# A change to a kernel

A Trainium2 kernel in raw Bass. Each change is traced through the code before it is run; then its result is given, and at the end why.

## The inputs

From the reference program:

~~~python
D_MODEL = 2048
BATCH = 1
SEQ = 256
DEPTH = 1
GRID_W = 64
CTX_LEN = 256
D_MIX = D_MODEL
GDN_HEADS = 8
GDN_DK = 128
GDN_DV = 128
GDN_W = GDN_HEADS * GDN_DV
FOURIER_W = D_MIX - GDN_W
FOURIER_GROUPS = 8
FOURIER_GC = FOURIER_W // FOURIER_GROUPS
CONV_K = 5
CHUNK = 64
D_FF = 5632
N_MOD = 9
RMS_EPS = 1e-6
L2_EPS = 1e-6
DT_MIN = 1e-3
DT_MAX = 1e-1
P_IN = 4 * GDN_W + 4 * GDN_HEADS + FOURIER_W
kernel_name = 'hybrid_gdn_fnet_macaron_prefix'
_drawn_inputs = setup_inputs
def setup_inputs(seed: int = 0) -> dict:
    key = jax.random.key(seed)
    ks = jax.random.split(key, 24)
    f32 = jnp.float32
    nrm = lambda kk, shape, fan: jax.random.normal(kk, shape, f32) * (fan ** -0.5)
    gain = lambda kk, shape: 1.0 + 0.02 * jax.random.normal(kk, shape, f32)
    dt = jnp.exp(jax.random.uniform(ks[14], (DEPTH, 2, GDN_HEADS), f32, math.log(DT_MIN), math.log(DT_MAX)))
    return {
        'x': jax.random.normal(ks[0], (BATCH, SEQ, D_MODEL), f32),
        'c': jax.random.normal(ks[1], (BATCH, D_MODEL), f32),
        'ctx': jax.random.normal(ks[2], (BATCH, CTX_LEN, D_MODEL), f32),
        'c_ctx': jax.random.normal(ks[3], (D_MODEL,), f32),
        'w_mod': 0.5 * nrm(ks[4], (DEPTH, D_MODEL, N_MOD * D_MODEL), D_MODEL),
        'b_mod': 0.02 * jax.random.normal(ks[5], (DEPTH, N_MOD * D_MODEL), f32),
        'g_pre': gain(ks[6], (DEPTH, 3, D_MODEL)),
        'g_post': gain(ks[7], (DEPTH, 3, D_MODEL)),
        'w1_gate': nrm(ks[8], (DEPTH, D_MODEL, D_FF), D_MODEL),
        'w1_up': nrm(ks[9], (DEPTH, D_MODEL, D_FF), D_MODEL),
        'w1_down': nrm(ks[10], (DEPTH, D_FF, D_MODEL), D_FF),
        'w_in': nrm(ks[11], (DEPTH, D_MODEL, P_IN), D_MODEL),
        'conv_w': nrm(ks[12], (DEPTH, CONV_K, 3 * GDN_W), CONV_K),
        'a_log': jnp.log(jax.random.uniform(ks[13], (DEPTH, 2, GDN_HEADS), f32, 1.0, 16.0)),
        'dt_bias': dt + jnp.log(-jnp.expm1(-dt)),
        'g_onorm': gain(ks[15], (DEPTH, GDN_DV)),
        'w_out': nrm(ks[16], (DEPTH, D_MIX, D_MODEL), D_MIX),
        'w2_gate': nrm(ks[17], (DEPTH, D_MODEL, D_FF), D_MODEL),
        'w2_up': nrm(ks[18], (DEPTH, D_MODEL, D_FF), D_MODEL),
        'w2_down': nrm(ks[19], (DEPTH, D_FF, D_MODEL), D_FF),
    }
def setup_inputs(seed=0):
    import zlib
    import numpy as np
    out = dict(_drawn_inputs(seed))
    spreads = {}
    factors = {'c_ctx': 3.379, 'g_pre': 5.954, 'g_post': 7.649, 'g_onorm': 8.0}
    for name, (base, spread) in spreads.items():
        noise = np.random.default_rng([zlib.crc32(name.encode()), seed]).standard_normal(out[name].shape)
        drawn = base * np.exp(spread * noise) if base else spread * noise
        out[name] = __import__('jax').numpy.asarray(drawn.astype(out[name].dtype))
    for name, factor in factors.items():
        out[name] = (out[name] * factor).astype(out[name].dtype)
    return out
~~~

## The kernel

This version passes the check below. Parts that the changes do not touch are left out, as marked.

~~~python
from contextlib import ExitStack
import numpy as np
import concourse.bass as bass
from concourse import mybir
F32 = mybir.dt.float32
F32R = mybir.dt.float32r
ALU = mybir.AluOpType
ACT = mybir.ActivationFunctionType
ds = bass.ds
P = 128
D = 2048
KT = D // P
CTX = 256
SEQ = 256
TOK = CTX + SEQ
DFF = 5632
HEADS = 8
# ... lines 18 to 21 left out
CHUNK = 64
STEPS = TOK // CHUNK
LSTEPS = SEQ // CHUNK
# ... lines 25 to 38 left out
class Segment:
    def __init__(self, before, iters, pattern):
# ... lines 41 to 43 left out
        self.at = [n for n, c in enumerate(pattern) if c == "w"]
        self.mods = [n for n, c in enumerate(pattern) if c == "m"]
# ... lines 46 to 49 left out
S_Q = Segment(S_KV, 2, PAT_IN)
S_Z = Segment(S_Q, 2, PAT_IN)
S_F = Segment(S_Z, 2, PAT_IN)
S_AB = Segment(S_F, 1, "w")
# ... lines 54 to 61 stand in the diff
    m, i = np.meshgrid(np.arange(P), np.arange(P), indexing="ij")
    same = m // CHUNK == i // CHUNK
    fwd = m < CHUNK
    incl = same & np.where(fwd, m <= i, m >= i)
    strict = same & np.where(fwd, m > i, m < i)
# ... lines 67 to 74 stand in the diff
    pc = 2 * np.pi * np.outer(c, c) / P
    pt = 2 * np.pi * (np.outer(t, t) % SEQ) / SEQ
    scale = 1.0 / np.sqrt(SEQ * P)
    cos_t = (np.cos(pt) * scale).reshape(2, P, SEQ).transpose(1, 0, 2).reshape(P, 2 * SEQ)
    sin_t = (-np.sin(pt) * scale).reshape(2, P, SEQ).transpose(1, 0, 2).reshape(P, 2 * SEQ)
    c2 = np.concatenate([x.astype(np.float64) for x in masks] + [np.cos(pc), np.sin(pc), cos_t, sin_t], 1)
    return c1, c2.astype(np.float32)
def build_layer(nc, x, c, ctx, c_ctx, w_mod, b_mod, g_pre, g_post, w1_gate, w1_up, w1_down, w_in, conv_w,
                a_log, dt_bias, g_onorm, w_out, w2_gate, w2_up, w2_down, const1, const2, out):
    with ExitStack() as es:
# ... lines 85 to 88 left out
        R_PARTS = R_RAW + 32768
        R_TMP = R_PARTS + 32768
# ... lines 91 to 93 left out
        def sb(name, shape, offset, dt=F32):
            size = int(np.prod(shape[1:])) * 4
            assert offset % 32 == 0 and offset + size <= R_END, name
            return nc.alloc_sbuf_tensor_at(name, shape, dt, offset=offset)
        class Bump:
            def __init__(self, at, end):
                self.at, self.end = at, end
            def __call__(self, name, shape, dt=F32):
# ... lines 102 to 135 left out
        convT = cb("convT", [P, 3 * HEADS, TAPS])
# ... lines 137 to 145 left out
        strict_b = cb("strict_b", [P, STEPS, CHUNK])
        o_out = cb("o_out", [P, SEQ])
        qh = cb("qh", [P, P])
        ident, ones = c1[:, 0:P], c1[:, P:2 * P]
# ... lines 150 to 159 stand in the diff
        sc_b = ra("sc_b", [P, N_HSC, STEPS])
        r_k = ra("r_k", [P, STEPS])
        r_2 = ra("r_2", [P, STEPS + LSTEPS])
        taps = ra("taps", [P, 3, TAPS])
        rp = Bump(R_PARTS, R_TMP)
        kc = rp("kc", [P, TOK])
        vc = rp("vc", [P, TOK])
        qc = rp("qc", [P, SEQ])
        kp = rp("kp", [P, STEPS, P])
        vp = rp("vp", [P, STEPS, P])
        qp = rp("qp", [P, LSTEPS, P])
# ... lines 171 to 180 stand in the diff
        pT = rx("pT", [P, LSTEPS, CHUNK])
        wT = rx("wT", [P, STEPS, P])
        vt = rx("vt", [P, STEPS, P])
        u_buf = rx("u_buf", [P, 2, P])
        st = rx("st", [P, 2, P])
        o_buf = rx("o_buf", [P, LSTEPS, P])
        f_in = rx("f_in", [P, SEQ])
        f_mid = rx("f_mid", [P, 2, 2 * P])
# ... lines 189 to 203 stand in the diff
        HALVES = (slice(0, CHUNK), slice(CHUNK, P))
        def flat(ap):
            return ap.rearrange("p a b -> p (a b)")
        def grp(ap, g):
# ... lines 208 to 213 stand in the diff
        vec_in, c1_in, x_re, c2_in, out_sem = sem("vec_in"), sem("c1_in"), sem("x_re"), sem("c2_in"), sem("out_sem")
        x_landed = [sem(f"x_landed{n}") for n in range(4)]
        raw_landed = [sem(f"raw_landed{n}") for n in range(RAW_SLOTS)]
        raw_free = [sem(f"raw_free{n}") for n in range(RAW_SLOTS)]
# ... lines 218 to 232 left out
        def chunk_src(w, rows, r0, n_rows, col, n_cols):
            return w[0].rearrange("(k p) n -> p k n", p=P)[:, ds(r0, n_rows), ds(col, n_cols)]
        mod_half, scaled_ctx = sem("mod_half"), sem("scaled_ctx")
        PER = {
# ... lines 237 to 245 stand in the diff
            "oss_eps": 1, "oss_root": 1, "oss_inv": 1, "z_ok": 1, "o_n1": 1, "o_n2": 1, "o_hi": 1, "o_lo": 1,
        }
        hs = {k: sem(k) for k in PER}
# ... lines 249 to 252 left out
        class Head:
            def __init__(self, eng, h):
                self.eng, self.h = eng, h
            def wait(self, name, n=None):
                self.eng.wait_ge(hs[name], self.h * PER[name] + (PER[name] if n is None else n))
            def last(self, *names):
                if isinstance(self.h, int) and self.h == 0:
                    return
                for name in names:
                    self.eng.wait_ge(hs[name], self.h * PER[name])
# ... lines 263 to 269 stand in the diff
        tb = Bump(R_RAW + 4 * (C2_COLS + N_SC * HEADS * STEPS), R_PARTS)
        ab_x, ab_abs, ab_e, ab_ln, ab_w, ab_r, ab_b, ab_g = (tb(n, [32, TOK]) for n in (
            "ab_x", "ab_abs", "ab_e", "ab_ln", "ab_w", "ab_r", "ab_b", "ab_g"))
        ab_pair = sb("ab_pair", [32, 2, STEPS, P], R_PARTS)
        block = es.enter_context(nc.Block())
        @block.sync
        def _(sp):
            def load(seg, i, n, src):
# ... lines 278 to 281 left out
                k = src.shape[1] if len(src.shape) == 3 else 1
# ... lines 283 to 286 left out
            def load_round(seg, i, g, mod_row_idx, gate, up, down):
                src = []
                for half in range(2):
                    for w in (gate, up):
                        for kh in range(2):
                            src.append(chunk_src(w, D, 8 * kh, 8, g * GROUP + 256 * half, 256))
                for nb in range(4):
                    src.append(chunk_src(down, DFF, g * GT, GT, 512 * nb, 512))
                for j, n in enumerate(seg.at):
# ... lines 296 to 323 left out
            sp.wait_ge(hs["o_lo"], HEADS)
            with sp.Fori(0, S_OUT.iters) as i:
                load_pairs(S_OUT, i, w_out, 0)
            with sp.Fori(0, S_F2.iters) as i:
# ... lines 328 to 334 left out
        def _(pool):
# ... lines 336 to 346 left out
            def step(ha, hb, hc):
                if ha is not None:
                    a = Head(pool, ha)
                    a.wait("coef_r2")
                    a.last("n_ok")
                    for g in range(2):
# ... lines 353 to 367 stand in the diff
            act.wait_ge(A["ab_x"], 1)
            nc.scalar.activation(ab_abs[:], ab_x[:], ACT.Abs).then_inc(A["ab_abs"], 1)
            act.wait_ge(A["ab_abs"], 1)
# ... lines 371 to 378 left out
            def center(c):
                c.wait("taps_ok")
                c.last("kp_ok", "vp_ok", "qp_ok")
                for n, (dst, src) in enumerate(((kc, kv[:, ds(c.h, 1), :]), (vc, kv[:, ds(c.h + HEADS, 1), :]),
                                                (qc, qzf[:, ds(c.h, 1), :]))):
                    tap = (1, 2, 0)[n]
                    nc.scalar.activation(dst[:], flat(src), ACT.Copy, scale=taps[:, tap, 2:3])\
                        .then_inc(hs["center"], 1)
            def silu_pairs(dst, src, name, d):
                if dst is qp:
                    o = dst[:].rearrange("p c (d j) -> p d c j", d=2)[:, d, :, :]
                    i_ = src[:].rearrange("p (c j) -> p c j", j=CHUNK)
                    i_ = i_[:, ::-1, :] if d else i_
                else:
                    o = dst[:].rearrange("p (g c) (d j) -> p g c d j", g=2, d=2)[:, :, :, d, :]
                    i_ = src[:].rearrange("p (g c j) -> p g c j", g=2, j=CHUNK)
# ... lines 395 to 401 left out
            def silu_vq(c):
# ... lines 403 to 411 left out
                nc.scalar.activation(f_in[:], flat(qzf[:, ds(c.h + 2 * HEADS, 1), :]), ACT.Copy)\
                    .then_inc(hs["f_stage"], 1)
            def keep_for_scan(a, b):
# ... lines 415 to 419 left out
                nc.scalar.activation(flat(kd_b[:]), flat(kd[:]), ACT.Copy).then_inc(hs["b_kd"], 1)
                nc.scalar.activation(flat(qp_b[:]), flat(qp[:]), ACT.Copy).then_inc(hs["b_qp"], 1)
                a.wait("p_ok")
                nc.scalar.activation(flat(pT_b[:]), flat(pT[:]), ACT.Copy).then_inc(hs["b_pT"], 1)
# ... lines 424 to 428 left out
                nc.scalar.activation(flat(sc_b[:]), flat(sc[:]), ACT.Copy).then_inc(hs["b_sc"], 1)
            def decays(a):
                a.wait("e_mm", 1)
                nc.scalar.activation(flat(d_mat[:]), ps[:, 3, :], ACT.Exp).then_inc(hs["e_exp"], 1)
                a.wait("e_mm", 2)
                nc.scalar.activation(flat(dT[:]), ps[:, 2, 0:SEQ], ACT.Exp).then_inc(hs["e_exp"], 1)
            def transposed(a):
# ... lines 436 to 445 stand in the diff
                a.last("b_sc")
                nc.scalar.activation(r_k[:], r_2[:, 0:STEPS], ACT.Sqrt).then_inc(hs["ss_root"], 1)
                nc.scalar.activation(sc[:, K_QS, 4:8], r_2[:, STEPS:], ACT.Sqrt, scale=1.0 / P)\
                    .then_inc(hs["ss_root"], 1)
            def y_out(a, lv, g):
# ... lines 451 to 457 stand in the diff
                if t:
                    b.wait("o_ok", t)
                nc.scalar.activation(qh[:], ps[:, 7, P:2 * P], ACT.Copy, scale=sc_b[:, K_GQS, s:s + 1])\
                    .then_inc(hs["qh_ok"], 1)
            def wv_out(a):
                for g in range(2):
                    a.wait("w_mm", g + 1)
                    nc.scalar.activation(flat(grp(wT, g)), ps[:, 2 + g, :], ACT.Copy).then_inc(hs["w_ok"], 1)
                for g in range(2):
                    a.wait("vt_mm", g + 1)
                    nc.scalar.activation(flat(grp(vt, g)), ps[:, g, :], ACT.Copy).then_inc(hs["vt_ok"], 1)
            def step(ha, hb, hc):
                a, b, c = (None if h is None else Head(act, h) for h in (ha, hb, hc))
                if a:
# ... lines 472 to 474 left out
                    nc.scalar.activation(flat(f_mid[:]), ps[:, 1, :], ACT.Copy).then_inc(hs["f_mid_ok"], 1)
# ... lines 476 to 508 left out
        def _(act):
            def split_hi(seg, i, j, b):
# ... lines 511 to 518 left out
                nc.scalar.activation(parts[:, unit % PART_SLOTS, 0, :], raw[:, slot, b * UNIT:(b + 1) * UNIT],
                                     ACT.Copy).then_inc(hi_ready, 1)
            def ffn_round(seg, i, G, N, gpart, mods, last=False):
                ubase = PART_SLOTS + 2 * seg.weight + 24 * i
                for u in range(24):
                    if u in (8, 16):
                        s = u // 8 - 1
                        act.wait_ge(h_ok, 2 * G + s + 2)
                        nc.scalar.activation(gpart[:, 0, 2 * s:2 * s + 2, :], h_f32[:, :, 0:N],
                                             ACT.Copy).then_inc(h_hi, 1)
# ... lines 529 to 538 left out
            def copy_mod_row(seg, i, row):
# ... lines 540 to 542 left out
                nc.scalar.activation(mod_row[:], ps[:, 7, :], ACT.Copy).then_inc(mod_copied, 1)
# ... lines 544 to 576 left out
            for k in range(KT):
                act.wait_ge(v_ok, 2 * k + 2)
                nc.scalar.activation(xn[:, 0, k, :], v_buf[:, k % 2, :], ACT.Copy).then_inc(v_hi, 1)
            act.wait_ge(raw_landed[S_A.pos % RAW_SLOTS], 16 * (S_A.pos // RAW_SLOTS + 1))
            for b in range(2):
                nc.scalar.activation(parts[:, b, 0, :], raw[:, S_A.pos % RAW_SLOTS, b * UNIT:(b + 1) * UNIT],
                                     ACT.Copy).then_inc(hi_ready, 1)
# ... lines 584 to 599 left out
            def pre(r, N, a, dst, keep):
                base = 32 * r + KT
                s0 = 0 if N == TOK else 1
                for k in range(KT):
# ... lines 604 to 606 left out
                    nc.scalar.activation(keep[:, k, :], a[:, k, N - SEQ:N], ACT.Copy).then_inc(kept, 1)
                root(3 + 2 * r, N, rb[:, 0:N])
                row = 3 * (r + 1)
                for k in range(KT):
# ... lines 611 to 618 left out
                    nc.scalar.activation(dst[:, 0, k, :], v_buf[:, k % 2, 0:N], ACT.Copy).then_inc(v_hi, 1)
            def in_pairs(seg, i, N, dst, tile, done):
                ubase = PART_SLOTS + 2 * seg.weight + 8 * i
                for u in range(8):
                    split_hi(seg, i, u // 2 + 1, u % 2)
                    if u % 4 == 3:
                        pr = u // 4
                        act.wait_ge(units_done, ubase + u + 1)
                        nc.scalar.activation(dst[:, ds(tile + 4 * i + 2 * pr, 2), :],
                                             ps[:, 2 * pr:2 * pr + 2, 0:N], ACT.Copy).then_inc(in_copied, 1)
# ... lines 629 to 640 left out
            def split_first(seg):
                for b in range(2):
                    unit = 2 * seg.weight + b
                    act.wait_ge(raw_landed[seg.pos % RAW_SLOTS], 16 * (seg.pos // RAW_SLOTS + 1))
                    nc.scalar.activation(parts[:, unit % PART_SLOTS, 0, :],
                                         raw[:, seg.pos % RAW_SLOTS, b * UNIT:(b + 1) * UNIT],
                                         ACT.Copy).then_inc(hi_ready, 1)
# ... lines 648 to 662 left out
        def mixer_dve(dve, link):
# ... lines 664 to 669 left out
            link(nc.vector.scalar_tensor_tensor(ab_r[:], ab_w[:], -1.0, ab_e[:], ALU.add, ALU.subtract))
            link(nc.vector.reciprocal(ab_g[:], ab_w[:]))
            link(nc.vector.tensor_tensor(ab_r[:], ab_r[:], ab_g[:], ALU.mult))
            dve.wait_ge(A["ab_ln"], 1)
            link(nc.vector.tensor_tensor(ab_r[:], ab_ln[:], ab_r[:], ALU.subtract))
            link(nc.vector.scalar_tensor_tensor(ab_g[:], ab_x[:], 0.0, ab_r[:], ALU.max, ALU.add))
            dve.wait_ge(A["ab_ea"], 1)
            link(nc.vector.tensor_scalar(ab_g[:], ab_g[:], ealog[:, 0:1], -1.0, ALU.mult, ALU.mult))
            dve.wait_ge(A["ab_b"], 1)
            for n, src in enumerate((ab_g, ab_b)):
                d4 = ab_pair[:, n].rearrange("p (g c) (d j) -> p g c d j", g=2, d=2)
                s4 = src[:].rearrange("p (g c j) -> p g c j", g=2, j=CHUNK)
# ... lines 682 to 685 left out
            for n in range(2):
                tr = ps[:, 1 + n, 0:256].rearrange("p (s a h) -> p a h s", a=4, h=HEADS)
                for half in range(2):
                    rows = slice(64 * half, 64 * half + 64)
                    nc.vector.tensor_copy(sc_all[rows, n, :, :], tr[rows, 2 * n + half, :, :])\
                        .then_inc(A["abT_ok"], 1)
            dve.wait_ge(A["gexp"], 1)
            dve.wait_ge(A["abT_ok"], 4)
            nc.vector.tensor_tensor(sc_all[:, K_BG].rearrange("p h s -> p (h s)"),
                                    sc_all[:, K_BETA].rearrange("p h s -> p (h s)"),
# ... lines 696 to 702 stand in the diff
            def take_taps(c):
                c.last("conv", "center")
                nc.vector.tensor_copy(taps[:], convT[:].rearrange("p (q h) t -> p q h t", h=HEADS)
                                      [:, :, ds(c.h, 1), :].rearrange("p q h t -> p q (h t)")).then_inc(hs["taps_ok"], 1)
            def conv(c, n):
# ... lines 708 to 711 left out
                dst, src, tap = ((kc, kv[:, ds(c.h, 1), :], 1), (vc, kv[:, ds(c.h + HEADS, 1), :], 2),
                                 (qc, qzf[:, ds(c.h, 1), :], 0))[t]
                src = flat(src)
# ... lines 715 to 726 left out
                nc.vector.scalar_tensor_tensor(o, s_, taps[:, tap, j:j + 1], o, ALU.mult, ALU.add)\
                    .then_inc(hs["conv"], 1)
            def scalars(a):
                a.last("b_sc", "vb_ok", "kbg_ok", "kd_ok", "sb_ok", "gm_ok", "coef_r")
# ... lines 731 to 733 left out
                a.last("e_mm")
                for g in range(2):
                    nc.vector.tensor_tensor(grp(gm, g), both(P_STRICT), coef(K_G, g, CHUNK), ALU.mult)\
                        .then_inc(hs["gm_ok"], 1)
# ... lines 738 to 744 stand in the diff
                                            PAIR_ID.unsqueeze(1).to_broadcast([P, n, CHUNK]), ALU.mult)\
                        .then_inc(hs["diag_ok"], 1)
                a.wait("diag_ok")
                a.last("ss_root")
                nc.vector.tensor_reduce(r_2[:], diag, axis=mybir.AxisListType.X, op=ALU.add).then_inc(hs["ss_ok"], 1)
# ... lines 750 to 754 left out
                nc.vector.tensor_tensor(sc[:, K_BR2:K_BR2 + 2, :], sc[:, K_BETA:K_BETA + 2, :],
                                        r_2[:, 0:STEPS].unsqueeze(1).to_broadcast([P, 2, STEPS]), ALU.mult)\
                    .then_inc(hs["coef_r2"], 1)
                a.wait("coef_r2")
            def token_k(a, g):
                a.last("b_kd", "w_mm")
                a.wait("kvT", g + 3)
                src = ps[:, 2 + g, :].rearrange("p (s c) -> p s c", s=4)
                nc.vector.tensor_tensor(grp(kd, g), src, coef(K_KD, g, P), ALU.mult).then_inc(hs["kd_ok"], 1)
                nc.vector.tensor_tensor(grp(kbg, g), src, coef(K_BGR2, g, P), ALU.mult).then_inc(hs["kbg_ok"], 1)
            def fnet_out(a):
                a.wait("f_b")
                a.last("f_lo")
                nc.vector.tensor_copy(f_out[:], ps[:, 1, 0:SEQ]).then_inc(hs["f_v"], 1)
            def chunk_half(a):
                a.wait("e_exp", 1)
                a.wait("kk_mm")
                a.last("x_mm")
                nc.vector.tensor_tensor(n_raw, d_mat[:], ps[:, 0, :].rearrange("p (s c) -> p s c", c=CHUNK),
                                        ALU.mult).then_inc(hs["n_half"], 1)
            def chunk_matrix(a):
# ... lines 776 to 802 stand in the diff
                    .then_inc(hs["coef_r"], 1)
                nc.vector.tensor_tensor(sc[:, K_GQS, 4:8], sc[:, K_GAMMA, 4:8], sc[:, K_QS, 4:8], ALU.mult)\
                    .then_inc(hs["coef_r"], 1)
                a.wait("coef_r")
                for g in range(2):
                    a.wait("kvT", 1 + g)
                    src = ps[:, 4 + g, :].rearrange("p (s c) -> p s c", s=4)
                    nc.vector.tensor_tensor(grp(vb, g), src, coef(K_BR, g, P), ALU.mult).then_inc(hs["vb_ok"], 1)
                a.wait("e_exp", 2)
                a.wait("qk_mm")
                a.last("b_pT")
                nc.vector.tensor_tensor(flat(pT[:]), flat(dT[:]), ps[:, 2, SEQ:2 * SEQ], ALU.mult)\
                    .then_inc(hs["p_half"], 1)
                a.wait("p_half")
                nc.vector.tensor_tensor(pT[:], pT[:], both(P_INCL), ALU.mult).then_inc(hs["p_ok"], 1)
                a.wait("f_hi")
                row = flat(xn2[:, 0, ds(a.h + HEADS, 1), :]).bitcast(F32)
# ... lines 820 to 834 stand in the diff
                b.wait("wh_mm", s + 1)
                if s >= 2:
                    b.wait("dh_mm", s - 1)
                if s >= 6:
                    b.wait("pu_mm", s - 5)
                nc.vector.tensor_tensor(u_buf[:, s % 2, :], vt[:, s, :], ps[:, 6, 256:256 + P], ALU.subtract)\
                    .then_inc(hs["u_ok"], 1)
            def scan_state(b, s):
                if s < STEPS - 1:
# ... lines 844 to 849 left out
                    for d in range(2):
                        if d and s >= 4:
                            b.wait("pu_mm", s - 3)
                        nc.vector.scalar_tensor_tensor(st[:, d, :], st[:, d, :],
                                                       sc_b[:, K_LASTF + d, s:s + 1], ps[:, 6 + d, 0:P],
                                                       ALU.mult, ALU.add).then_inc(hs["st_ok"], 1)
                if s >= 4:
# ... lines 857 to 859 left out
                    nc.vector.scalar_tensor_tensor(o_buf[:, t, :], ps[:, 7, 2 * P:3 * P], sc_b[:, K_QS, s:s + 1],
                                                   qh[:], ALU.mult, ALU.add).then_inc(hs["o_ok"], 1)
# ... lines 862 to 866 left out
            def output(b, part):
# ... lines 868 to 876 left out
                nc.vector.scalar_tensor_tensor(o_out[:], ps[:, 7, 256:512], onorm[:, 0:1], r_o[:],
                                               ALU.mult, ALU.mult).then_inc(hs["o_n1"], 1)
# ... lines 879 to 945 left out
        def _(dve):
            own = sem("dve_own")
            own_n = [0]
            def link(ins):
                ins.then_inc(own, 1)
                own_n[0] += 1
                dve.wait_ge(own, own_n[0])
# ... lines 953 to 966 left out
            def ffn_round(seg, i, G, N, gpart, a, mods, last=False):
                ubase = PART_SLOTS + 2 * seg.weight + 24 * i
                for u in range(24):
                    if u in (8, 16):
# ... lines 971 to 974 left out
                        nc.vector.tensor_tensor(h_f32[:, :, 0:N], silu_g[:, :, 0:N], ps[:, up:up + 2, 0:N],
                                                ALU.mult).then_inc(h_ok, 1)
# ... lines 977 to 982 left out
                    if u >= 16 and u % 2:
                        j = (u - 17) // 2
                        for t in range(4):
                            bank = (2, 3, 6, 4)[t]
# ... lines 987 to 994 left out
            def place_mod(row):
                dve.wait_ge(mod_T, row + 1)
                src = ps[:, 5, :].rearrange("p (j c t) -> p t c j", c=4, t=32)
                for s in range(2):
                    ins = nc.vector.tensor_tensor(
# ... lines 1000 to 1012 left out
            nc.vector.tensor_scalar(rstd[:], ssq[:], 1.0 / D, EPS, ALU.mult, ALU.add).then_inc(ms_ok, 1)
# ... lines 1014 to 1027 left out
            for k in range(KT):
# ... lines 1029 to 1032 left out
                for s in range(2):
                    nc.vector.tensor_scalar(v_buf[:, k % 2, s * CTX:(s + 1) * CTX],
                                            ps[:, k % 4, s * CTX:(s + 1) * CTX],
                                            pre_a[:, s, k:k + 1], modT[:, 0, s, k:k + 1],
                                            ALU.mult, ALU.add).then_inc(v_ok, 1)
                dve.wait_ge(v_hi, k + 1)
                nc.vector.tensor_tensor(xn[:, 1, k, :], v_buf[:, k % 2, :], xn[:, 0, k, :].bitcast(F32),
                                        ALU.subtract).then_inc(xn_ok, 1)
# ... lines 1041 to 1048 left out
            def inv_root(n, src, N, total):
                dve.wait_ge(sq_used, total)
                nc.vector.tensor_scalar(rb[:, 0:N], src, 1.0 / D, EPS, ALU.mult, ALU.add).then_inc(ms_ok, 1)
# ... lines 1052 to 1054 left out
            def post(r, N, w, a, resid):
# ... lines 1056 to 1058 left out
                for k in range(KT):
                    for s in range(s0, 2):
                        c0 = (s - s0) * SEQ
                        nc.vector.scalar_tensor_tensor(a[:, k, c0:c0 + SEQ], a[:, k, c0:c0 + SEQ],
                                                       post_g[:, s, k:k + 1], rb[:, c0:c0 + SEQ],
                                                       ALU.mult, ALU.mult).then_inc(gated, 1)
# ... lines 1065 to 1071 left out
            def pre(r, N, a, dst):
# ... lines 1073 to 1075 left out
                def lo(k):
                    dve.wait_ge(v_hi, KT * (r + 1) + k + 1)
                    nc.vector.tensor_tensor(dst[:, 1, k, :], v_buf[:, k % 2, 0:N], dst[:, 0, k, :].bitcast(F32),
                                            ALU.subtract).then_inc(xn_ok, 1)
                dve.wait_ge(kept, KT * (r + 1))
                for k in range(KT):
                    for s in range(s0, 2):
                        c0 = (s - s0) * SEQ
                        ins = nc.vector.scalar_tensor_tensor(a[:, k, c0:c0 + SEQ], a[:, k, c0:c0 + SEQ],
# ... lines 1085 to 1111 left out
        def mixer_pe(pe):
            A = ab_sem
            def mm(o, lhsT, rhs, start=True, stop=True):
                return nc.tensor.matmul(o, lhsT, rhs, start=start, stop=stop)
# ... lines 1116 to 1127 left out
            def inc(ins, name):
                ins.then_inc(hs[name], 1)
            def pair_mm(bank, col, lhsT, rhs, width=CHUNK):
                for rows in HALVES:
                    last = mm(ps[rows, bank, col:col + width], lhsT[rows], rhs[rows])
                return last
# ... lines 1134 to 1147 left out
            def products_k(a):
# ... lines 1149 to 1158 left out
                inc(last, "qq_mm")
            def fnet_channels(a):
                a.wait("f_stage")
                a.wait("diag_ok")
                for t in range(2):
                    last = mm(ps[:, 1, 256 * t:256 * t + 256], f_in[:, P * t:P * t + P], dft_c)
                inc(last, "f_a")
            def fnet_positions(a):
                a.wait("f_mid_ok")
                for n, (f, t) in enumerate(((0, 0), (0, 1), (1, 0), (1, 1))):
                    last = mm(ps[:, 1, 0:SEQ], f_mid[:, t, P * f:P * f + P], dft_t[:, f, t, :], n == 0, n == 3)
                inc(last, "f_b")
            def decay_sums(a):
# ... lines 1172 to 1174 left out
                inc(mm(ps[:, 3, :], INCL, flat(gm[:])), "e_mm")
            def products_q(a):
                a.wait("qp_ok")
                for s in range(LSTEPS):
                    for rows in HALVES:
                        last = mm(ps[rows, 2, SEQ + CHUNK * s:SEQ + CHUNK * s + CHUNK], kp[:, 4 + s, rows],
                                  qp[:, s, rows])
                inc(last, "qk_mm")
                for s in range(LSTEPS):
                    last = pair_mm(2, CHUNK * s, gm[:, 4 + s, :], P_INCL)
# ... lines 1185 to 1231 stand in the diff
                    b.wait("st_ok", 2 * s)
                    b.wait("u_ok", s)
                else:
                    b.wait("w_ok")
# ... lines 1236 to 1238 left out
                mm(ps[0:64, 6, 256:256 + P], wT[:, s, 0:64], st[:, 0, :])
                inc(mm(ps[64:128, 6, 256:256 + P], wT[:, s, 64:128], st[:, 1, :]), "wh_mm")
                if s >= 4:
# ... lines 1242 to 1246 left out
                    mm(ps[0:64, 7, P:2 * P], qp_b[:, t, 0:64], st[:, 0, :])
                    inc(mm(ps[64:128, 7, P:2 * P], qp_b[:, t, 64:128], st[:, 1, :]), "qh_mm")
# ... lines 1249 to 1252 left out
            def scan_write(b, s):
                if s < STEPS - 1:
# ... lines 1255 to 1329 left out
        def _(pe):
            def mm(o, lhsT, rhs, start, stop):
                return nc.tensor.matmul(o, lhsT, rhs, start=start, stop=stop)
# ... lines 1333 to 1366 left out
            def ffn_round(seg, i, G, N, a, hp, mods):
# ... lines 1368 to 1384 left out
                for j in range(8, 12):
                    for b in range(2):
# ... lines 1387 to 1391 left out
                        for t in range(4):
                            bank = (2, 3, 6, 4)[t]
# ... lines 1394 to 1433 left out
            def sum_squares(n0, N):
                for k in range(KT):
                    pe.wait_ge(sq_ok, n0 + k + 1)
                    mm(ps[:, 7, 0:N], ones, sq_buf[:, k % 2, 0:N], k == 0, k == KT - 1).then_inc(sq_used, 1)
# ... lines 1438 to 1441 left out
            for k in range(KT):
# ... lines 1443 to 1447 left out
                if k >= 2:
# ... lines 1449 to 1451 left out
                    mm(ps[:, 7, :], ones, sq_buf[:, k % 2, :], k == 2, False).then_inc(sq_used, 1)
            for k in range(KT, KT + 2):
                pe.wait_ge(sq_ok, KT + k - 1)
                mm(ps[:, 7, :], ones, sq_buf[:, k % 2, :], False, k == KT + 1).then_inc(sq_used, 1)
# ... lines 1456 to 1478 left out
            pe.wait_ge(hs["o_lo"], HEADS)
            pe.wait_ge(hs["f_lo"], HEADS)
# ... lines 1481 to 1519 left out
~~~

## The check

Each version is built for the chip and then run in the instruction-level simulator with its race detector on. The run must end, and the outputs must be finite and agree with the reference within bounds. A version can fail by a data race, a semaphore race, a deadlock, NaN or inf, wrong values, a read of memory that it has not written, or a refusal by the build. The simulator fills memory that was never written with NaN and refuses most reads of bytes that still belong to an earlier tile.

## Change 1, to the kernel above

~~~diff
--- before.py
+++ after.py
@@ -54,8 +54,8 @@
 S_OUT = Segment(S_AB, 4, PAT_IN)
 S_F2 = Segment(S_OUT, ROUNDS - 1, PAT_B)
 S_F2L = Segment(S_F2, 1, PAT_B)
-N_FULL = 11
-N_PAIR = 3
+N_FULL = 4
+N_PAIR = 10
 C2_COLS = N_FULL * P + N_PAIR * CHUNK + 2 * P + 4 * SEQ
 def shape_constants():
     c1 = np.concatenate([np.eye(P), np.ones((P, P))], 1).astype(np.float32)
@@ -67,8 +67,7 @@
     masks = [incl, strict, np.broadcast_to(fwd, (P, P)), np.broadcast_to(~fwd, (P, P))]
     def level(s):
         return strict & (m // (2 * s) == i // (2 * s)) & (m // s != i // s)
-    masks += [level(1), level(1).T] + [level(s).T for s in (2, 4, 8, 16, 32)]
-    small = [np.eye(P), incl, strict]
+    small = [np.eye(P), incl, strict, level(1), level(1).T] + [level(s).T for s in (2, 4, 8, 16, 32)]
     masks += [np.concatenate([x[:CHUNK, :CHUNK], x[CHUNK:, CHUNK:]], 0) for x in small]
     t = np.arange(SEQ)
     c = np.arange(P)
@@ -150,10 +149,10 @@
         ra = Bump(R_RAW, R_PARTS)
         c2 = ra("c2", [P, C2_COLS])
         sc_all = ra("sc_all", [P, N_SC, HEADS, STEPS])
-        g_T = ra("g_T", [P, STEPS, P])
-        g_S = ra("g_S", [P, STEPS, P])
-        g_Y = ra("g_Y", [P, STEPS, P])
-        g_C = ra("g_C", [P, STEPS, P])
+        g_T = ra("g_T", [P, STEPS, CHUNK])
+        g_S = ra("g_S", [P, STEPS, CHUNK])
+        g_Y = ra("g_Y", [P, STEPS, CHUNK])
+        g_C = ra("g_C", [P, 5, STEPS, CHUNK])
         sq_o = ra("sq_o", [P, SEQ])
         r_o = ra("r_o", [P, SEQ])
         sc = ra("sc", [P, N_HSC, STEPS])
@@ -171,10 +170,10 @@
         kbg = rp("kbg", [P, STEPS, P])
         kd = rp("kd", [P, STEPS, P])
         vb = rp("vb", [P, STEPS, P])
-        n_mat = rp("n_mat", [P, STEPS, P])
+        n_mat = rp("n_mat", [P, STEPS, CHUNK])
         f_out = rp("f_out", [P, SEQ])
         rx = Bump(R_XN + 32768, R_ACC)
-        n_T = rx("n_T", [P, STEPS, P])
+        n_T = rx("n_T", [P, STEPS, CHUNK])
         gm = rx("gm", [P, STEPS, CHUNK])
         d_mat = rx("d_mat", [P, STEPS, CHUNK])
         dT = rx("dT", [P, LSTEPS, CHUNK])
@@ -189,15 +188,13 @@
         kd_b = rx("kd_b", [P, STEPS, P])
         pT_b = rx("pT_b", [P, LSTEPS, CHUNK])
         qp_b = rx("qp_b", [P, LSTEPS, P])
-        def flat_front(t, n):
-            return t[:].rearrange("p a b -> p (a b)")[:, 0:n * CHUNK].rearrange("p (a b) -> p a b", b=CHUNK)
         mask = [c2[:, n * P:(n + 1) * P] for n in range(N_FULL)]
-        INCL, STRICT, HALF_F, HALF_B, M1, M1T = mask[:6]
-        LEVEL_T = mask[6:]
+        INCL, STRICT, HALF_F, HALF_B = mask
         pair_mask = [c2[:, N_FULL * P + n * CHUNK:N_FULL * P + (n + 1) * CHUNK] for n in range(N_PAIR)]
-        PAIR_ID, P_INCL, P_STRICT = pair_mask
-        diag = flat_front(n_T, STEPS + LSTEPS)
-        n_raw = flat_front(g_Y, STEPS)
+        PAIR_ID, P_INCL, P_STRICT, M1, M1T = pair_mask[:5]
+        LEVEL_T = pair_mask[5:]
+        diag = g_C[:].rearrange("p l s c -> p (l s) c")[:, 0:STEPS + LSTEPS, :]
+        n_raw = g_Y[:]
         C_DFT = N_FULL * P + N_PAIR * CHUNK
         dft_c = c2[:, C_DFT:C_DFT + 2 * P]
         dft_t = c2[:, C_DFT + 2 * P:].rearrange("p (f t n) -> p f t n", f=2, t=2)
@@ -208,6 +205,12 @@
             return ap[:, 4 * g:4 * g + 4, :]
         def both(m):
             return m.unsqueeze(1).to_broadcast([P, 4, m.shape[1]])
+        def every(m):
+            return m.unsqueeze(1).to_broadcast([P, STEPS, m.shape[1]])
+        def pair_cols(bank, g):
+            return ps[:, bank + g, 0:256]
+        def solved(lv, g):
+            return 2 * lv + g if lv else 1
         ps = es.enter_context(nc.psum_tensor("ps", [P, 8, 512], F32))
         def sem(name):
             return es.enter_context(nc.semaphore(name))
@@ -237,9 +240,9 @@
             "taps_ok": 1, "center": 3, "conv": 20,
             "sc_ok": 1, "gm_ok": 2, "kp_ok": 2, "vp_ok": 2, "qp_ok": 2, "qq_mm": 1, "diag_ok": 2, "ss_ok": 1, "ss_eps": 1,
             "ss_inv": 1, "ss_root": 2, "coef_r2": 1, "coef_r": 2, "sb_ok": 2, "kvT": 4, "kbg_ok": 2, "kd_ok": 2,
-            "vb_ok": 2, "e_mm": 2, "e_exp": 2, "kk_mm": 1, "qk_mm": 1, "n_half": 1, "n_ok": 2, "p_half": 1,
-            "p_ok": 1, "nT_mm": 2, "nT_ok": 2, "ts_half": 4, "t_ok": 10, "s_ok": 12, "c_mask": 10, "y_mm": 10,
-            "y_ok": 10, "x_mm": 10, "w_mm": 2, "vt_mm": 2, "w_ok": 2, "vt_ok": 2,
+            "vb_ok": 2, "e_mm": 2, "e_exp": 2, "kk_mm": 1, "qk_mm": 1, "n_half": 1, "n_ok": 1, "p_half": 1,
+            "p_ok": 1, "nT_mm": 1, "nT_ok": 1, "ts_half": 2, "t_ok": 9, "s_ok": 11, "c_mask": 5, "y_mm": 10,
+            "y_ok": 10, "xt_mm": 8, "x_mm": 10, "w_mm": 2, "vt_mm": 2, "w_ok": 2, "vt_ok": 2,
             "f_stage": 1, "f_a": 1, "f_mid_ok": 1, "f_b": 1, "f_v": 1, "f_hi": 1, "f_lo": 1,
             "b_sc": 1, "b_qp": 1, "b_kd": 1, "b_pT": 1, "st_zero": 1, "wh_mm": 8, "u_ok": 8, "dh_mm": 7,
             "st_ok": 14, "qh_mm": 4, "pu_mm": 4, "qh_ok": 4, "o_ok": 4, "oT_mm": 1, "osq": 1, "oss_mm": 1,
@@ -263,7 +266,7 @@
         def run_heads(eng, step):
             step(None, None, 0)
             step(0, None, 1)
-            with eng.Fori(0, HEADS - 2) as i:
+            for i in range(HEADS - 2):
                 step(i + 1, i, i + 2)
             step(HEADS - 1, HEADS - 2, None)
             step(None, HEADS - 1, None)
@@ -353,15 +356,11 @@
                         nc.gpsimd.tensor_tensor(grp(strict_b, g), both(P_STRICT),
                                                 sc[:, K_BR2, 4 * g:4 * g + 4].unsqueeze(2)
                                                 .to_broadcast([P, 4, CHUNK]), ALU.mult).then_inc(hs["sb_ok"], 1)
+                    a.wait("nT_ok")
+                    a.last("y_mm")
                     for lv in range(5):
-                        for g in range(2):
-                            a.wait("nT_ok", g + 1)
-                            if lv:
-                                a.wait("y_mm", 2 * (lv - 1) + g + 1)
-                            else:
-                                a.last("y_mm")
-                            nc.gpsimd.tensor_tensor(grp(g_C, g), grp(n_T, g), both(LEVEL_T[lv]), ALU.mult)\
-                                .then_inc(hs["c_mask"], 1)
+                        nc.gpsimd.tensor_tensor(g_C[:, lv], n_T[:], every(LEVEL_T[lv]), ALU.mult)\
+                            .then_inc(hs["c_mask"], 1)
             run_heads(pool, step)
         def mixer_act(act):
             A = ab_sem
@@ -436,10 +435,9 @@
                 a.wait("f_v")
                 nc.scalar.activation(flat(xn2[:, 0, ds(a.h + HEADS, 1), :]), f_out[:], ACT.Copy)\
                     .then_inc(hs["f_hi"], 1)
-                for g in range(2):
-                    a.wait("nT_mm", g + 1)
-                    nc.scalar.activation(flat(grp(n_T, g)), ps[:, 3 - 2 * g, :], ACT.Copy)\
-                        .then_inc(hs["nT_ok"], 1)
+                a.wait("nT_mm")
+                a.last("c_mask")
+                nc.scalar.activation(flat(n_T[:]), ps[:, 3, :], ACT.Copy).then_inc(hs["nT_ok"], 1)
             def norms(a):
                 a.wait("ss_inv")
                 a.last("vb_ok")
@@ -451,7 +449,7 @@
                 a.wait("y_mm", 2 * lv + g + 1)
                 if lv:
                     a.wait("x_mm", 2 * (lv - 1) + g + 1)
-                nc.scalar.activation(flat(grp(g_Y, g)), ps[:, g, :], ACT.Copy).then_inc(hs["y_ok"], 1)
+                nc.scalar.activation(flat(grp(g_Y, g)), pair_cols(0, g), ACT.Copy).then_inc(hs["y_ok"], 1)
             def query_state(b, s):
                 t = s - 4
                 b.wait("qh_mm", t + 1)
@@ -696,7 +694,6 @@
                                     sc_all[:, K_GAMMA].rearrange("p h s -> p (h s)"), ALU.mult)\
                 .then_inc(A["ab_bg"], 1)
             dve.wait_ge(A["ab_bg"], 1)
-            link(nc.vector.memset(n_mat[:], 0.0))
             link(nc.vector.memset(sc[:], 0.0))
             def coef(k, g, width):
                 return sc[:, k, 4 * g:4 * g + 4].unsqueeze(2).to_broadcast([P, 4, width])
@@ -738,7 +735,7 @@
             def norms(a):
                 a.wait("kk_mm")
                 a.wait("qq_mm")
-                a.last("c_mask")
+                a.last("y_mm")
                 for bank, n0, n in ((0, 0, STEPS), (1, STEPS, LSTEPS)):
                     nc.vector.tensor_tensor(diag[:, n0:n0 + n, :],
                                             ps[:, bank, 0:CHUNK * n].rearrange("p (s c) -> p s c", c=CHUNK),
@@ -776,27 +773,17 @@
                 a.wait("sb_ok")
                 a.wait("n_half")
                 a.last("nT_mm", "ts_half")
-                for rows in HALVES:
-                    nc.vector.tensor_tensor(n_mat[rows, :, rows], n_raw[rows], strict_b[rows], ALU.mult)\
-                        .then_inc(hs["n_ok"], 1)
+                nc.vector.tensor_tensor(n_mat[:], n_raw, strict_b[:], ALU.mult).then_inc(hs["n_ok"], 1)
                 a.wait("n_ok")
                 a.last("t_ok", "s_ok", "y_mm", "w_mm", "vt_mm")
-                for g in range(2):
-                    nc.vector.tensor_tensor(grp(g_T, g), grp(n_mat, g), both(M1), ALU.mult)\
-                        .then_inc(hs["ts_half"], 1)
+                nc.vector.tensor_tensor(g_T[:], n_mat[:], every(M1), ALU.mult).then_inc(hs["ts_half"], 1)
             def first_level(a):
-                for g in range(2):
-                    a.wait("ts_half", g + 1)
-                    nc.vector.tensor_tensor(grp(g_T, g), both(ident), grp(g_T, g), ALU.subtract)\
-                        .then_inc(hs["t_ok"], 1)
-                for g in range(2):
-                    a.wait("nT_ok", g + 1)
-                    nc.vector.tensor_tensor(grp(g_S, g), grp(n_T, g), both(M1T), ALU.mult)\
-                        .then_inc(hs["ts_half"], 1)
-                for g in range(2):
-                    a.wait("ts_half", g + 3)
-                    nc.vector.tensor_tensor(grp(g_S, g), both(ident), grp(g_S, g), ALU.subtract)\
-                        .then_inc(hs["s_ok"], 1)
+                a.wait("ts_half", 1)
+                nc.vector.tensor_tensor(g_T[:], every(PAIR_ID), g_T[:], ALU.subtract).then_inc(hs["t_ok"], 1)
+                a.wait("nT_ok")
+                nc.vector.tensor_tensor(g_S[:], n_T[:], every(M1T), ALU.mult).then_inc(hs["ts_half"], 1)
+                a.wait("ts_half", 2)
+                nc.vector.tensor_tensor(g_S[:], every(PAIR_ID), g_S[:], ALU.subtract).then_inc(hs["s_ok"], 1)
             def late(a):
                 a.wait("ss_root")
                 nc.vector.tensor_tensor(sc[:, K_BR, :], sc[:, K_BETA, :], r_k[:], ALU.mult)\
@@ -820,15 +807,14 @@
                 nc.vector.tensor_tensor(flat(xn2[:, 1, ds(a.h + HEADS, 1), :]), f_out[:], row, ALU.subtract)\
                     .then_inc(hs["f_lo"], 1)
             def level(a, lv, g):
+                if lv < 4:
+                    a.wait("xt_mm", 2 * lv + g + 1)
+                    a.wait("t_ok", solved(lv, g))
+                    nc.vector.tensor_tensor(flat(grp(g_T, g)), flat(grp(g_T, g)), pair_cols(2, g),
+                                            ALU.subtract).then_inc(hs["t_ok"], 1)
                 a.wait("x_mm", 2 * lv + g + 1)
-                if lv < 4:
-                    a.wait("t_ok", 2 * lv + g + 1)
-                    nc.vector.tensor_tensor(grp(g_T, g), grp(g_T, g),
-                                            ps[:, 2 + g, :].rearrange("p (s c) -> p s c", s=4),
-                                            ALU.subtract).then_inc(hs["t_ok"], 1)
-                a.wait("s_ok", 2 * lv + g + 1)
-                nc.vector.tensor_tensor(grp(g_S, g), grp(g_S, g),
-                                        ps[:, 4 + g, :].rearrange("p (s c) -> p s c", s=4),
+                a.wait("s_ok", solved(lv, g))
+                nc.vector.tensor_tensor(flat(grp(g_S, g)), flat(grp(g_S, g)), pair_cols(4, g),
                                         ALU.subtract).then_inc(hs["s_ok"], 1)
             def scan_u(b, s):
                 b.wait("vt_ok")
@@ -1185,47 +1171,47 @@
                 inc(last, "e_mm")
             def transposed(a):
                 a.wait("e_exp", 1)
-                a.wait("f_v")
                 a.wait("n_ok")
-                for g in range(2):
-                    for s in range(4):
-                        last = mm(ps[:, 3 - 2 * g, P * s:P * s + P], n_mat[:, 4 * g + s, :], ident)
-                    inc(last, "nT_mm")
+                for s in range(STEPS):
+                    last = pair_mm(3, CHUNK * s, n_mat[:, s, :], PAIR_ID)
+                inc(last, "nT_mm")
             def y_level(a, lv, g):
-                a.wait("t_ok", 2 * lv + g + 1)
-                a.wait("c_mask", 2 * lv + g + 1)
+                a.wait("t_ok", solved(lv, g))
+                a.wait("c_mask", lv + 1)
                 if lv:
                     a.wait("y_ok", 2 * (lv - 1) + g + 1)
                 else:
                     a.wait("n_half")
-                    a.wait("nT_ok")
+                    a.wait("f_v")
                 for s in range(4 * g, 4 * g + 4):
-                    last = mm(ps[:, g, P * (s % 4):P * (s % 4) + P], g_C[:, s, :], g_T[:, s, :])
+                    last = pair_mm(g, CHUNK * (s % 4), g_C[:, lv, s, :], g_T[:, s, :])
                 inc(last, "y_mm")
             def x_level(a, lv, g):
                 a.wait("y_ok", 2 * lv + g + 1)
-                a.wait("s_ok", 2 * lv + g + 1)
+                a.wait("s_ok", solved(lv, g))
                 if lv == 0:
                     a.wait("vb_ok", g + 1)
                     a.wait("p_half")
-                    a.wait("nT_ok")
                 if lv < 4:
                     for s in range(4 * g, 4 * g + 4):
-                        mm(ps[:, 2 + g, P * (s % 4):P * (s % 4) + P], g_S[:, s, :], g_Y[:, s, :])
+                        last = pair_mm(2 + g, CHUNK * (s % 4), g_S[:, s, :], g_Y[:, s, :])
+                    inc(last, "xt_mm")
                 for s in range(4 * g, 4 * g + 4):
-                    last = mm(ps[:, 4 + g, P * (s % 4):P * (s % 4) + P], g_Y[:, s, :], g_S[:, s, :])
+                    last = pair_mm(4 + g, CHUNK * (s % 4), g_Y[:, s, :], g_S[:, s, :])
                 inc(last, "x_mm")
             def solve(a):
                 a.wait("s_ok")
-                a.wait("t_ok", 10)
+                a.wait("t_ok")
                 a.wait("y_ok")
                 for g in range(2):
-                    for s in range(4):
-                        last = mm(ps[:, 2 + g, P * s:P * s + P], kbg[:, 4 * g + s, :], g_S[:, 4 * g + s, :])
+                    for s in range(4 * g, 4 * g + 4):
+                        for half, rows in enumerate(HALVES):
+                            o = P * (s % 4) + CHUNK * half
+                            last = mm(ps[:, 2 + g, o:o + CHUNK], kbg[rows, s, :], g_S[rows, s, :])
                     inc(last, "w_mm")
                 for g in range(2):
-                    for s in range(4):
-                        last = mm(ps[:, g, P * s:P * s + P], g_S[:, 4 * g + s, :], vb[:, 4 * g + s, :])
+                    for s in range(4 * g, 4 * g + 4):
+                        last = pair_mm(g, P * (s % 4), g_S[:, s, :], vb[:, s, :], P)
                     inc(last, "vt_mm")
             def scan_read(b, s):
                 if s:
~~~

### Trace

1. Hunks in order.
 - Constants and masks: `N_FULL` 11→4, `N_PAIR` 3→10; the level masks become [128,64] pair masks.
 - `ra`: `g_T`, `g_S`, `g_Y` become [P,8,64]; `g_C` becomes [P,5,8,64]. `n_mat` and `n_T` halve.
 - Views: `diag` moves from `n_T` to `g_C`; `n_raw` is `g_Y`. Helpers `every`, `pair_cols`, `solved` are added.
 - `PER`: new counts for `n_ok`, `nT_mm`, `nT_ok`, `ts_half`, `t_ok`, `s_ok`, `c_mask`; new `xt_mm`.
 - `run_heads`: `Fori` becomes a Python loop.
 - Pool: five whole-head masks into `g_C`, with hoisted waits.
 - ACT: one `n_T` copy from bank 3; 256-column `y_out`.
 - DVE: `n_mat` memset dropped; `norms`, `chunk_matrix`, `first_level` and `level` changed.
 - PE: `transposed`, `y_level`, `x_level` and `solve` use 64-row halves in banks 0 to 5.

2. Masks and space. `masks` holds four full entries and `INCL, STRICT, HALF_F, HALF_B = mask` unpacks four. `small` has 3+2+5 = 10 entries, so `pair_mask[:5]` and five `LEVEL_T` match. C2_COLS = 512+640+256+1024 = 2432, and the concatenation has the same width. In `ra`, three tiles of 2048 B plus `g_C` of 10240 B make 16384 B, equal to the four old 4096 B tiles, while `c2` shrinks by 1792 B. No region grows; 9728 and the sizes of the other changed tiles are multiples of 32.

3. Do the `ab_*` tiles now overlay something live? They start after `sc_all`, eight of 2048 B, again exactly covering `g_T` to `g_C`. DVE takes the ACT results through the `ab_*` waits, and DVE waits `abT_ok` 4 after the pair data went through PE. The first head writes come after that, and Pool's come after `coef_r2`. Closed.

4. Unrolling. Head numbers are now the ints 0 to 7. `wait` yields h·PER + n, and `last` returns only at h = 0, which occurs once per role. `ds(c.h, 1)` already took ints in the peeled steps. The printed lines hold nothing that needs a loop register.

5. Semaphore counts per head. `n_ok` 1, `nT_mm` 1, `nT_ok` 1. `ts_half`: one in `chunk_matrix`, one in `first_level`, 2. `t_ok`: 1 + 4 levels × 2 = 9. `s_ok`: 1 + 10 = 11. `c_mask` 5. `xt_mm`: 4×2 = 8. `x_mm` 10. All equal `PER`, so head h waits from the right base.

6. Is `solved` off by one? After `first_level` the count is 1. Level 0 gives 2 (g=0) and 3 (g=1); level lv gives 2lv+g+2. A level lv reader needs level lv−1 of its own group: 2(lv−1)+g+2 = 2lv+g, which is `solved`. For lv=0 it is 1. At lv=4, g=1 it is 9, which is all of `t_ok` and the ninth `s_ok`. Correct, given the ascending level order that the old counts also encoded.

7. `n_mat`, `n_T` and zeros. The memset goes, but `nc.vector.tensor_tensor(n_mat[:], n_raw, strict_b[:], ALU.mult)` now writes every element, so no off-diagonal half is left unwritten. `transposed` puts 8×64 = 512 columns in bank 3, after `e_exp` 1 read that bank. `pair_mm` gives n^T in each half.

8. ACT overwriting `n_T` of head h−1: Pool's read is covered by `a.last("c_mask")`. DVE's M1T read is ordered otherwise: `a.last("nT_mm", "ts_half")` precedes `n_mat`, then `n_ok`, `nT_mm`, and only then ACT. Both readers are finished.

9. `diag` in `g_C` (768 of 2560 elements). DVE writes it after `a.last("y_mm")`, and PE waited `c_mask` before `y_mm`, so old writes and reads are over. Pool's new masks wait `coef_r2`, which uses `r_2` reduced from `diag`; hence the reduction is done. Can Pool's fifth mask overtake a reader? `a.last("y_mm")` requires all ten of the previous head. Closed. The rearrange merges l stride 512 with s stride 64 over 8, so it is a legal single step.

10. `n_raw` on `g_Y`: DVE writes after `a.last("x_mm")`, and `xt_mm` precedes it in PE order. ACT's first `g_Y` write needs `y_mm`, which needs `t_ok`, `ts_half` and `n_ok`; the read is complete.

11. Bank reuse. y writes bank g: bank 0 needs `n_half`, bank 1 needs fnet's copy, and the moved `a.wait("f_v")` is in `y_level` at lv 0. x writes banks 2 and 3: `p_half` covers bank 2. Does bank 3 lose its guard with the dropped `nT_ok`? `y_ok` ← `y_mm` ← `c_mask` ← `nT_ok` supplies it. Banks 4 and 5 have `vb_ok`.

12. The early `xt_mm` inside a level. At lv=0, g=0, PE issues four pairs to bank 2 (`xt_mm` 1), then four to bank 4 (`x_mm` 1). DVE reads bank 2 while PE writes bank 4, a different bank. It updates `g_T`; PE's remaining x matmuls read only `g_Y` and `g_S`. `g_S` is written only after `x_mm`. The middle trip lv=2, g=1 waits `xt_mm` 6, `t_ok` 5, `x_mm` 6, `s_ok` 5. At lv=1, PE rewrites bank 2 only after `y_ok` 3, whose `y_mm` needed `t_ok` 2, hence after DVE's read. The last trip, lv=4, g=1, has no `xt_mm` and waits `x_mm` 10. No hazard.

13. Arithmetic. `g_C` as lhsT gives (N∘L)T. `g_S` against `g_Y` gives T(N∘L)T, and the swapped product gives its transpose. All factors are block diagonal by 64, so halves suffice, and each half's masks are its own diagonal block.

14. `solve`. `vt`: `g_S[rows]` transposed against `vb[rows]` gives 64 by 128 at the half's partitions. `w`: `kbg[rows]` transposed against `g_S[rows]` gives 128 by 64 at column P·(s%4)+64·half; s=5, half 1 is column 192 of bank 3. Each is a single start/stop matmul into its own columns, so clearing written-bits loses no sum. All of bank 2+g is written before `wv_out` copies it.

15. Is the `w` write pair a bank conflict? Rows 0:64 and 64:128 are different row tiles, and both write all 128 partitions of one bank. The Trainium skill's PSUM page says such writes from different row tiles can collide in one bank and quadrant, at disjoint columns too, and that software must order them. Nothing here does. `pair_mm` differs: its halves land in different quadrants. On silicon this is a real exposure. Whether the simulator models two in-order matmuls of one engine as concurrent is not settled by the printed lines, and `scan_write`, the nearest old use of halves, is left out. The numbers are right either way in program order.

16. Deadlock. Pool waits `nT_ok` once, then finishes all five masks without waiting on this head's y. PE's `f_v` wait moved later, and ACT's new wait concerns the previous head. No cycle appears.

17. Forecast. Counts, values, space and cross-engine orders all close. The riskiest new access is `diag` in `g_C`, closed by `a.last("y_mm")` and Pool's `coef_r2`. The one remaining exposure is the two-row-tile write of `w` into one bank, which would count as a bank conflict if the checker modelled it. A pass is the likelier outcome.

Verdict before the run: it passes the check (chance of passing: 77 in 100).

### Result

The version failed with a data race.

~~~text
PsumBankConflict: PSUM bank conflict (core 0): PE WRITE(ps) and the earlier PE WRITE(ps) both use PSUM bank 2, partitions 0-31, and nothing orders them: the earlier instruction is PE instruction #9422 and engine PE is only synchronized with PE instructions through #9421. PSUM collision: two Tensor Engine matmuls from different row tiles (stationary operands at SBUF partitions 0 and 64, tiling mode 64x128) write the same PSUM bank quadrant (partitions 0-127 and 0-127) without ordering. The PE array runs different row tiles of one tiling mode concurrently; on trn2 this is NRT error 1004 (PSUM_COLLISION) at 4 or more fp32 columns per matmul and silently wrong sums at 1-2 columns.
Prior Instruction I-10140 :  PE Matmult wait:S[y_ok]>=10 out=[dt.float32@ps_set+1024:[[4096, 128], [1, 64]]] in=[dt.float32@g_S_92_set:[[512, 64], [1, 64]], dt.float32@kbg_108_set:[[1024, 64], [1, 128]]] start_tensor_calc=True stop_tensor_calc=True tile_size=(64, 128) tile_position=(0, 0) 
Current Instruction I-10141 :  PE Matmult out=[dt.float32@ps_set+1088:[[4096, 128], [1, 64]]] in=[dt.float32@g_S_92_set+32768:[[512, 64], [1, 64]], dt.float32@kbg_108_set+65536:[[1024, 64], [1, 128]]] start_tensor_calc=True stop_tensor_calc=True tile_size=(64, 128) tile_position=(64, 0) 
~~~

## Trying a fix

Step 15 found this: I-10140 and I-10141 are the `w` matmuls for s=0, row tiles 0 and 64, at byte offsets 1024 and 1088 of `ps` as printed, both in bank 2 over partitions 0-127. Each half needs its own bank; `wv_out` must gather the halves.

~~~diff
--- before.py
+++ after.py
@@ -459,7 +459,8 @@
                     .then_inc(hs["qh_ok"], 1)
             def wv_out(a):
-                for g in range(2):
-                    a.wait("w_mm", g + 1)
-                    nc.scalar.activation(flat(grp(wT, g)), ps[:, 2 + g, :], ACT.Copy).then_inc(hs["w_ok"], 1)
+                for half, rows in enumerate(HALVES):
+                    a.wait("w_mm", half + 1)
+                    nc.scalar.activation(wT[:, :, rows], ps[:, 2 + half, :].rearrange("p (s c) -> p s c", c=CHUNK),
+                                         ACT.Copy).then_inc(hs["w_ok"], 1)
                 for g in range(2):
                     a.wait("vt_mm", g + 1)
@@ -1204,9 +1205,7 @@
                 a.wait("t_ok")
                 a.wait("y_ok")
-                for g in range(2):
-                    for s in range(4 * g, 4 * g + 4):
-                        for half, rows in enumerate(HALVES):
-                            o = P * (s % 4) + CHUNK * half
-                            last = mm(ps[:, 2 + g, o:o + CHUNK], kbg[rows, s, :], g_S[rows, s, :])
+                for half, rows in enumerate(HALVES):
+                    for s in range(STEPS):
+                        last = mm(ps[:, 2 + half, CHUNK * s:CHUNK * s + CHUNK], kbg[rows, s, :], g_S[rows, s, :])
                     inc(last, "w_mm")
                 for g in range(2):
~~~

Bank 2 receives only row tile 0 and bank 3 only row tile 64, eight 64-column products each, exactly 512 columns. `w_mm` and `w_ok` stay at 2, and `wT` keeps its layout. The full `t_ok` and `s_ok` waits order the earlier `x_level` writes. `scan_read` awaits both copies. The remaining risk is a later head: the run stopped in the first solve, and some reuse waits of banks 2 and 3 are left out. Chance of passing: 80 in 100.

The patched version passed the check.

The run confirms that one bank per row tile in `solve`, with `wv_out` gathering `wT`, passes the check; it was not run on a chip. This cures the fault without an added wait. The try's "Each half needs its own bank" is too strict: a wait for one row tile's completed writes before the other row tile writes the bank would also order them. The try's "byte offsets 1024 and 1088" is false: these count elements, since a partition of `ps` steps 4096, so they are columns 0 and 64 of bank 2. What goes is the alternation of row tiles within each `s`.

## Why change 1 failed

The deciding rule is in the message and in the Trainium skill's PSUM page: matmuls from different row tiles may not write one bank and quadrant concurrently, and software must order them. Before the change, one matmul per `s` contracted all 128 rows of `kbg[:, 4 * g + s, :]`, so there was a single row tile. A chip would be harmed: the page measured error 1004 at 4 or more fp32 columns.

The trace in hindsight. Step 15 found the exact pair and the right page rule, then discounted it: "Whether the simulator models two in-order matmuls of one engine as concurrent is not settled by the printed lines". The check counts a race as a failure, and `solve` has no wait between the halves. Being issued in order was treated as mitigating, although the Trainium skill's tensor-engine page has matmuls of different row tiles running concurrently.

The closing sentence of step 15, "The numbers are right either way in program order", is no support, because in-order issue does not keep the two writes apart. For the two writes into one bank, step 14 relied on written-bits and disjoint columns, which do not protect here. Step 17 named the exposure again, but ranked `diag` in `g_C` as the riskiest new access and forecast a pass. The missing order is inside one engine, so "cross-engine orders all close" does not cover it. Step 15 drew the contrast with `pair_mm` correctly, and it should have decided the forecast.

To carry over. When a full-height matmul is split into partition halves, check whether the two row tiles write the same PSUM bank and quadrant; disjoint columns and issue order do not make that safe, while separate banks, separate output quadrants, or a wait for the first tile's completed writes do.
